# Two-layer conditioned transformer with differential attention, convolution, token mixing and an MLP

A Trainium2 kernel in Tile, and a series of changes to it. Each change is traced through the code, then its result is given.

The kernel keeps the residual x on chip and runs two layers, each a mixer (four heads of differential attention, two gated convolutions, two token-mixing blocks) followed by an MLP in two halves. The operands of the projections are split into a high and a low float32r part, and `mm3` adds three products in PSUM. Weights stream from wall in one fixed order: `refill()` loads and splits a block, `chunk()` hands out the oldest. `manual_schedule` keeps TensorE, ScalarE, VectorE and GpSimd in the order in which the code issues their work, and that order comes from a software clock: projections call `tick()`, and generators for attention, normalisation and modulation resume after the numbers of ticks given in `WAIT`. Semaphores follow from the issue order of reads and writes, and tiles of one tag share a fixed number of slots.

## The kernel

This version passes the check below.

~~~python
import heapq
import math
from contextlib import ExitStack
import concourse.bass as bass
import concourse.tile as tile
from concourse import mybir
from concourse._compat import with_exitstack
F32 = mybir.dt.float32
F32R = mybir.dt.float32r
AF = mybir.ActivationFunctionType
ALU = mybir.AluOpType
AX = mybir.AxisListType
P = 128
DM = 1024
KT = DM // P
DEPTH = 2
TP = 128
TS = 256
T = TP + TS
NH = 4
GRID_W = 64
EPS = 1e-6
FT = 4 * DM // P
HALF = FT // 2
NPRE = (3, 3)
PARTS = 4
WAIT = {
    "sums_up": (8, 7),
    "sums_down": (5, 0),
    "hid0": (1, 1),
    "hid1": (3, 3),
    "later": (4, 4),
    "later2": (4, 6),
    "spread": (2, 0),
    "final": (4, 3, 3, 3),
    "rstd": (3, 9),
    "at0": (1, 1),
    "at1": (2, 1),
    "at2": (3, 3),
    "at3": (2, 2),
    "at4": (5, 5),
    "at5": (1, 3),
    "at6": (4, 2),
    "at7": (2, 2),
    "at8": (2, 2),
    "at9": (2, 2),
    "at10": (3, 4),
    "at11": (1, 1),
    "at12": (1, 1),
    "k0": (1, 1),
    "k1": (5, 5),
    "k2": (1, 3),
    "q0": (1, 1),
    "q1": (5, 6),
    "q2": (1, 2),
    "fh0": (14, 16),
    "fh1": (2, 5),
    "fh2": (2, 2),
    "fh3": (5, 5),
    "cv0": (1, 3),
    "cv1": (2, 2),
    "cv2": (2, 3),
    "cm0": (1, 1),
    "sy": (2, 2),
    "normed": (3, 3),
    "wait_normed": (1, 28),
    "mix": (4, 4),
    "heads": (4, 1),
    "mods": (5, 0),
    "mods0": (2, 0),
    "sums": (7, 0),
    "sums0": (58, 0),
    "unit0": (24, 17),
    "head": (24, 24),
    "late": (0, 0),
    "unit": (8, 8),
}
GROUPS = ((0, 0, TP), (1, TP, T))
S_BMOD, S_NMIX, S_NMLP, S_SUBLN, S_CW, S_CB = 0, 48, 56, 64, 65, 71
S_LAYER = 73
S_FINAL = DEPTH * S_LAYER
S_ALL = S_FINAL + KT
Q0, K0, V0, GB0, GC0, XI0, U0, VS0 = 0, 512, 1024, 1536, 1792, 2048, 2304, 2560
TE = T + 2
@with_exitstack
def dit_kernel(ctx, tc, xT, cT, wmod, wmodT, wall, ck, cv, ws, lam, bs_in, small, rope, ident_in, yT, kT_out, v_out):
    nc = tc.nc
    const = ctx.enter_context(tc.tile_pool(name="const", bufs=1))
    wpool = ctx.enter_context(tc.tile_pool(name="wpool", bufs=1))
    work = ctx.enter_context(tc.tile_pool(name="work", bufs=2))
    ps = ctx.enter_context(tc.tile_pool(name="ps", bufs=1, space=bass.MemoryType.PSUM))
    ET = mybir.EngineType
    ctx.enter_context(tc.manual_schedule(engines={ET.PE, ET.Activation, ET.DVE, ET.Pool}))
    mm = nc.tensor.matmul
    ahead = wpool.tile([P, 1024], F32, tag="raw", name="raw", bufs=6)
    nc.sync.dma_start(ahead, wmod[0, 0])
    c_sb = const.tile([P, KT, 2], F32, name="c_sb")
    nc.sync.dma_start(c_sb, cT)
    ident = const.tile([P, P], F32, name="ident")
    x = const.tile([P, KT, T], F32, name="x")
    sm = const.tile([P, S_ALL], F32, name="sm")
    bs = const.tile([P, DEPTH, 2, P], F32, name="bs")
    rp = const.tile([P, 2, TS], F32, name="rp")
    ones_d = const.tile([P, P], F32, name="ones_d")
    nc.vector.memset(ones_d, 1.0 / DM)
    sel = const.tile([P, 2], F32, name="sel")
    sh = const.tile([P, KT, 32], F32, name="sh")
    nc.vector.memset(sh, 0.0)
    nc.scalar.preload_act_table_set("natural_log_exp_and_others")
    sct = const.tile([P, KT, 32], F32, name="sct")
    nc.vector.memset(sct, 0.0)
    se = const.tile([P, KT, 2], F32, name="se")
    nc.scalar.activation(se, c_sb, AF.Exp, scale=-1.0)
    nc.vector.tensor_scalar_add(se, se, 1.0)
    nc.vector.reciprocal(se, se)
    nc.vector.tensor_mul(sct[:, :, 0:2], c_sb, se)
    queue = []
    clock = [0, 0]
    def start(gen, delay=0):
        clock[1] += 1
        heapq.heappush(queue, (clock[0] + delay, clock[1], gen))
    def step():
        _, _, gen = heapq.heappop(queue)
        wait = next(gen, None)
        if wait is not None:
            start(gen, wait)
    def go(gen):
        wait = next(gen, None)
        if wait is not None:
            start(gen, wait)
    def tick(n=1):
        for _ in range(n):
            clock[0] += 1
            while queue and queue[0][0] <= clock[0]:
                step()
    def drain():
        while queue:
            clock[0] = max(clock[0], queue[0][0])
            step()
    def once(f, *args):
        f(*args)
        yield from ()
    def steps(gen, n, every):
        for i in range(n):
            next(gen, None)
            if i < n - 1:
                yield every
    ready = []
    state = {"chunk": 0}
    def raw_chunk(src):
        r = wpool.tile([P, 1024], F32, tag="raw", name="raw", bufs=6)
        nc.sync.dma_start(r, src)
        return r
    def refill(r=None):
        i = state["chunk"]
        if i == wall.shape[0]:
            return
        state["chunk"] = i + 1
        if r is None:
            r = raw_chunk(wall[i])
        hi = wpool.tile([P, 1024], F32R, tag="whi", name="whi", bufs=4)
        lo = wpool.tile([P, 1024], F32R, tag="wlo", name="wlo", bufs=4)
        ready.append((hi, lo))
        nc.scalar.copy(hi, r)
        yield 2
        nc.vector.tensor_sub(lo, r, hi.bitcast(F32))
    def chunk():
        return ready.pop(0)
    def acc_tile(name="acc"):
        return ps.tile([P, 512], F32, tag="acc", name=name, bufs=4)
    def misc_tile(name="misc"):
        return ps.tile([P, 512], F32, tag="misc", name=name, bufs=3)
    def temp(name):
        return work.tile([P, T], F32, name=name, tag="tA", bufs=4)
    def mm3(out, w, a, wsl, asl, first, last):
        (wh, wl), (ah, al) = w, a
        mm(out, wh[wsl], ah[asl], start=first, stop=False)
        mm(out, wh[wsl], al[asl], start=False, stop=False)
        mm(out, wl[wsl], ah[asl], start=False, stop=last)
    modv = [const.tile([P, 6, KT, 2], F32, name=f"modv{d}") for d in range(DEPTH)]
    amix = [const.tile([P, KT, 2], F32, name=f"amix{d}") for d in range(DEPTH)]
    amlp = [const.tile([P, KT, 2], F32, name=f"amlp{d}") for d in range(DEPTH)]
    def mod_done(d, v, base, dts=slice(0, KT)):
        def column(o):
            c = sm[:, d * S_LAYER + o + dts.start : d * S_LAYER + o + dts.stop]
            return c.unsqueeze(2).to_broadcast([P, dts.stop - dts.start, 2])
        nc.vector.tensor_add(modv[d][:, v, dts], base[:, dts], column(S_BMOD + v * KT))
        if v in (1, 4):
            nc.vector.scalar_tensor_tensor(
                (amix if v == 1 else amlp)[d][:, dts],
                modv[d][:, v, dts],
                1.0,
                column(S_NMIX if v == 1 else S_NMLP),
                ALU.add,
                ALU.mult,
            )
    def mod_products():
        for i, (d, v) in enumerate(MOD_PE):
            pm = ps.tile([P, 256], F32, tag="mod", name="pm", bufs=1)
            tr = work.tile([P, KT, 32], F32, name="tr", tag="rtmp", bufs=1)
            n = per = PARTS if i == 0 else 1
            width = 256 // n
            for f in range(n):
                own = slice(f * width, f * width + width)
                for q in range(KT // per):
                    w = ahead if (i, f, q) == (0, 0, 0) else raw_chunk(wmod[i, f * KT // per + q])
                    for k in range(per):
                        kt = q * per + k
                        for j in range(4):
                            mm(
                                pm[32 * j : 32 * j + 32, own],
                                sct[:, kt, :],
                                w[:, (4 * k + j) * width : (4 * k + j + 1) * width],
                                start=(kt == 0),
                                stop=(kt == KT - 1),
                            )
                    yield
                dts = slice(f * KT // n, (f + 1) * KT // n)
                nc.vector.transpose(tr[:, dts].rearrange("p a b -> p (a b)"), pm[:, own])
                mod_done(d, v, tr[:, :, 0:2], dts)
                yield
    hh = const.tile([P, KT, TE], F32R, name="hh")
    hl = const.tile([P, KT, TE], F32R, name="hl")
    cb = const.tile([P, 2, DM], F32, name="cb")
    rows = const.tile([P, 256], F32R, name="rows")
    pick = const.tile([P, 4, 2], F32R, name="pick")
    def spread_silu():
        part = work.tile([P, 2, KT, 32], F32, name="part", tag="e")
        hr = work.tile([P, KT, 2], F32R, name="hr", bufs=1)
        nc.gpsimd.memset(part[:, 0], 0.0)
        nc.scalar.copy(hr, sct[:, :, 0:2])
        nc.vector.tensor_copy(part[:, 0, :, 0:2], hr.bitcast(F32))
        nc.vector.tensor_sub(part[:, 0, :, 2:4], sct[:, :, 0:2], hr.bitcast(F32))
        nc.vector.transpose(*(part[:, i].rearrange("p a b -> p (a b)") for i in (1, 0)))
        nc.scalar.copy(rows, part[:, 1].rearrange("p a b -> p (a b)"))
        ident4 = ident.rearrange("p (j g) -> p j g", j=4)
        nc.vector.tensor_add(pick, ident4[:, :, 0:2], ident4[:, :, 2:4])
        nc.vector.reduce_sum(sel, ident.rearrange("p (j g) -> p g j", j=4)[:, 0:2], axis=AX.X)
        yield
        for g in range(2):
            out = cb[:, g].rearrange("p (k j c) -> p j k c", k=KT, j=4)
            for j in (0, 2):
                pb = misc_tile("pb")
                for i in range(2):
                    mm(pb[:, 256 * i : 256 * i + 256], pick[:, j + i, g : g + 1].to_broadcast([P, P]), rows, start=True, stop=True)
                nc.scalar.copy(out[:, j : j + 2], pb.rearrange("p (j k c) -> p j k c", j=2, k=KT))
                yield
    def mod_sums():
        for i, (d, v) in enumerate(MOD_DVE):
            mr = work.tile([P, KT, 2], F32, name="mr", bufs=2)
            for dt in range(KT):
                w = raw_chunk(wmodT[i, dt])
                for g in range(2):
                    junk = work.tile([P, DM], mybir.dt.bfloat16, name="junk", bufs=1)
                    nc.vector.scalar_tensor_tensor(
                        junk, w, 1.0, cb[:, g], ALU.mult, ALU.mult, accum_out=mr[:, dt, g : g + 1]
                    )
                    if (dt, g) == (KT - 1, 1):
                        mod_done(d, v, mr)
                    yield
    products = mod_products()
    sums = mod_sums()
    stat = {}
    def stat_tile(dt, eng=nc.gpsimd):
        sq = temp("sq")
        nc.scalar.activation(sq, x[:, dt, :], AF.Square)
        if dt == 0:
            stat["sq0"] = sq
        elif dt == 1:
            stat["acc"] = work.tile([P, T], F32, name="sacc", bufs=1)
            nc.vector.scalar_tensor_tensor(stat["acc"], stat["sq0"], 8.0 * EPS, sq, ALU.add, ALU.add)
        else:
            eng.tensor_add(stat["acc"], stat["acc"], sq)
    def rsqrt_refined(y, a, ms):
        nc.vector.tensor_mul(a, y, y)
        nc.vector.scalar_tensor_tensor(a, a, -0.5, ms, ALU.mult, ALU.mult)
        nc.vector.scalar_tensor_tensor(y, a, 1.5, y, ALU.add, ALU.mult)
    def rstd_of_x():
        pm = misc_tile("pstat")
        mm(pm[:, 0:T], ones_d, stat["acc"], start=True, stop=True)
        y = stat["rstd"] = work.tile([P, T], F32, name="rstd", bufs=1)
        yield 2
        nc.scalar.activation(y, pm[:, 0:T], AF.Ln)
        nc.scalar.activation(y, y, AF.Exp, scale=-0.5)
        yield 2
        a = work.tile([P, T], F32, name="rtmp", tag="rtmp", bufs=1)
        rsqrt_refined(y, a, pm[:, 0:T])
    def normed(scale, shift, every):
        def times(dt):
            t = temp("t")
            for g, a, b in GROUPS:
                nc.vector.scalar_tensor_tensor(
                    t[:, a:b], x[:, dt, a:b], scale[:, dt, g : g + 1], stat["rstd"][:, a:b], ALU.mult, ALU.mult
                )
            return t
        t = times(0)
        for dt in range(KT):
            for g, a, b in GROUPS:
                nc.scalar.activation(hh[:, dt, a:b], t[:, a:b], AF.Identity, bias=shift[:, dt, g : g + 1])
            ahead = times(dt + 1) if dt + 1 < KT else None
            for g, a, b in GROUPS:
                nc.vector.scalar_tensor_tensor(
                    hl[:, dt, a:b], t[:, a:b], shift[:, dt, g : g + 1], hh[:, dt, a:b].bitcast(F32),
                    ALU.add, ALU.subtract,
                )
            t = ahead
            if dt + 1 < KT:
                yield every
    def scaled_high(dt, scale):
        for g, a, b in GROUPS:
            nc.scalar.activation(hh[:, dt, a:b], x[:, dt, a:b], AF.Identity, scale=scale[:, dt, g : g + 1])
    def scaled_low(dt, scale):
        for g, a, b in GROUPS:
            nc.vector.scalar_tensor_tensor(
                hl[:, dt, a:b], x[:, dt, a:b], scale[:, dt, g : g + 1], hh[:, dt, a:b].bitcast(F32),
                ALU.mult, ALU.subtract,
            )
    def shift_columns(shift):
        nc.scalar.copy(hh[:, :, T:TE], shift)
        nc.vector.tensor_sub(hl[:, :, T:TE], shift, hh[:, :, T:TE].bitcast(F32))
    def residual(dt, pacc, gate):
        for g, a, b in GROUPS:
            nc.vector.scalar_tensor_tensor(
                x[:, dt, a:b], pacc[:, a:b], gate[:, dt, g : g + 1], x[:, dt, a:b], ALU.mult, ALU.add
            )
    def final_scale(dt, cols=slice(0, T)):
        xs = x[:, dt, cols]
        nc.scalar.activation(xs, xs, AF.Identity, scale=sm[:, S_FINAL + dt : S_FINAL + dt + 1])
    def finish_x(dt, pacc, gate, scale, last=False):
        residual(dt, pacc, gate)
        if scale is not None:
            yield 1
            scaled_high(dt, scale)
            yield 1
            scaled_low(dt, scale)
            stat_tile(dt)
        elif last:
            yield 1
            stat_tile(dt)
            final_scale(dt)
    def proj_tiles(a, n=1, cols=T, name="acc", order=tuple(range(KT)), later=0, make=acc_tile):
        w = [chunk() for _ in range(n)]
        pt = [make(name) for _ in range(n)]
        for i0, kt in enumerate(order):
            for i in range(n):
                mm3(pt[i][:, 0:cols], w[i], a, (slice(None), slice(kt * P, kt * P + P)),
                    (slice(None), kt, slice(0, cols)), i0 == 0, i0 == KT - 1)
                tick()
        for _ in range(n):
            start(refill(), later) if later else go(refill())
        return pt if n > 1 else pt[0]
    def proj_tokens(a, width):
        n = 512 // width
        acc = [acc_tile("nat") for _ in range(-(-3 // n))]
        out = [acc[i // n][:, i % n * width : (i % n + 1) * width] for i in range(3)]
        per = 1024 // width
        for c in range(KT // per):
            wh, wl = chunk()
            for i in range(per):
                kt = c * per + i
                cols = slice(i * width, i * width + width)
                for tt in range(T // P):
                    ah = a[0][:, kt, tt * P : tt * P + P]
                    al = a[1][:, kt, tt * P : tt * P + P]
                    o = out[tt]
                    mm(o, ah, wh[:, cols], start=(kt == 0 and tt % n == 0), stop=False)
                    mm(o, ah, wl[:, cols], start=False, stop=False)
                    mm(o, al, wh[:, cols], start=False, stop=(kt == KT - 1 and (tt % n == n - 1 or tt == 2)))
                    if width == 512 or tt < 2:
                        tick(1 if tt < 2 else 2)
            go(refill())
        return out
    def shift_products(raws, bias, t0, t1):
        n = t1 - t0
        pb = misc_tile("psh")
        for r in range(2):
            for j in range(4):
                kt = 4 * r + j
                mm(pb[32 * j : 32 * j + 32, 0 : n * P], sh[:, kt, :], raws[:, t0:t1, kt * P : kt * P + P],
                   start=(r == 0), stop=(r == 1))
        yield 2
        sb = work.tile([P, 512], F32, name="shb", tag="e")
        nc.scalar.copy(sb[:, 0 : n * P], pb[:, 0 : n * P])
        yield 2
        po = misc_tile("psb")
        for i in range(n):
            mm(po[:, 2 * i : 2 * i + 2], sb[:, i * P : i * P + P], sel, start=True, stop=True)
        yield 2
        nc.vector.tensor_copy(bias[:, t0:t1], po[:, 0 : 2 * n].rearrange("p (i g) -> p i g", g=2))
    z = const.tile([P, T + 3], F32, name="z")
    nc.gpsimd.memset(z, 0.0)
    ZSEG = ((0, TP, 1), (TP, T, 2))
    KSEG = ((0, 0, TP, 0), (1, TP, T, 2 * TP))
    neg_lam = const.tile([P, DEPTH], F32, name="neg_lam")
    subg = const.tile([P, DEPTH], F32, name="subg")
    def lambdas(d):
        li = 0.8 - 0.6 * math.exp(-0.3 * d)
        lv = work.tile([P, 4, 64], F32, name="lv", tag="e")
        nc.sync.dma_start(lv, lam[d])
        yield 2
        pr = work.tile([P, 2, 64], F32, name="lpr", bufs=1)
        nc.vector.tensor_mul(pr, lv[:, 0::2, :], lv[:, 1::2, :])
        s2 = work.tile([P, 2], F32, name="ls", bufs=1)
        nc.vector.reduce_sum(s2, pr, axis=AX.X)
        nc.scalar.activation(s2, s2, AF.Exp)
        yield 1
        nc.vector.tensor_sub(neg_lam[:, d : d + 1], s2[:, 1:2], s2[:, 0:1])
        nc.vector.tensor_scalar_add(neg_lam[:, d : d + 1], neg_lam[:, d : d + 1], -li)
        s = d * S_LAYER + S_SUBLN
        nc.vector.tensor_scalar_mul(subg[:, d : d + 1], sm[:, s : s + 1], 1.0 - li)
    for d in range(DEPTH):
        lay = d * S_LAYER
        wt = {name: waits[d] for name, waits in WAIT.items() if len(waits) == DEPTH}
        a = (hh, hl)
        bias = work.tile([P, 2 * NPRE[d], 2], F32, name=f"bias{d}", bufs=1)
        def evict(i):
            h = i // 2
            if i % 2 == 0:
                for g, s0, s1, off in KSEG:
                    nc.vector.tensor_mul(k_t[:, h, off : off + s1 - s0], pre[i][:, s0:s1], stat["rstd"][:, s0:s1])
            else:
                nc.vector.scalar_tensor_tensor(
                    q_t[:, h], pre[i][:, 0:T], 0.125, stat["rstd"], ALU.mult, ALU.mult
                )
        def mixer_tiles():
            mix = wpool.tile([P, HALF * T], F32, tag="hidL", name="mix")
            return (
                mix[:, 0:1152].rearrange("p (h t) -> p h t", h=3),
                mix[:, 1152:2688].rearrange("p (h t) -> p h t", h=3),
                mix[:, 2688:4224].rearrange("p (n c) -> p n c", n=3),
                mix[:, 4224:4736],
                mix[:, 4736:5248].rearrange("p (g t) -> p g t", g=NH),
                mix[:, 5248:6016].rearrange("p (n c) -> p n c", n=3),
            )
        if d == 0:
            raws = wpool.tile([P, 2 * NPRE[d], 1024], F32, tag="hidH", name="raws")
            w2 = [refill(raws[:, i]) for i in range(2 * NPRE[d])]
            spread = spread_silu()
            def load_raw(i):
                nc.sync.dma_start(raws[:, i], wall[i])
            def split(i):
                next(w2[i])
                next(w2[i], None)
            def scaled(dt):
                scaled_high(dt, amix[d])
                scaled_low(dt, amix[d])
            def load_x(dt):
                nc.sync.dma_start(x[:, dt], xT[:, dt])
            next(products)
            nc.sync.dma_start(sm, small)
            next(products)
            load_raw(0)
            load_x(0)
            load_x(1)
            for i in range(1, 4):
                load_raw(i)
            nc.sync.dma_start(ident, ident_in)
            next(w2[0])
            next(products)
            next(w2[0], None)
            for dt in range(2):
                scaled(dt)
            for i in range(1, 4):
                split(i)
            pre = [acc_tile("pkq") for _ in range(4)]
            w4 = [chunk() for _ in range(4)]
            def pre_step(j, kt):
                mm3(pre[j][:, 0:T], w4[j], a, (slice(None), slice(kt * P, kt * P + P)),
                    (slice(None), kt, slice(0, T)), kt == 0, kt == KT - 1)
                tick()
            for f in range(PARTS - 1):
                for s in range(8):
                    pre_step(s // 2, 2 * f + s % 2)
                    if s in ((5, 6), (0, 2), (0, 1))[f]:
                        next(products)
                for dt in (2 * f + 2, 2 * f + 3):
                    load_x(dt)
                if f == PARTS - 2:
                    for i in (4, 5):
                        load_raw(i)
                next(products)
                for dt in (2 * f + 2, 2 * f + 3):
                    scaled(dt)
                for dt in (2 * f, 2 * f + 1):
                    stat_tile(dt, eng=nc.vector)
                if f == 0:
                    next(spread)
            for dt in (KT - 2, KT - 1):
                stat_tile(dt, eng=nc.vector)
            def shifted():
                yield from steps(products, KT + 1, 2)
                nc.vector.tensor_copy(sh[:, :, 0:2], modv[0][:, 0])
                yield wt["wait_normed"]
                yield from normed(amix[d], modv[d][:, 0], wt["normed"])
            start(shifted(), 1)
            start(steps(spread, 4, 3), wt["spread"])
            start(rstd_of_x(), wt["rstd"])
            q_t, k_t, v_t, cv_t, wsT, vsn = mixer_tiles()
            for k in (4, 5):
                start(w2[k], 4 * k - 14)
            for i in range(4):
                start(once(evict, i), 10 + i)
            for j in range(4):
                for kt in (KT - 2, KT - 1):
                    pre_step(j, kt)
            for _ in range(2):
                start(refill(), wt["later2"])
            for i in (4, 5):
                pre.append(proj_tiles(a, 1, T, "pkq", later=wt["later"], make=misc_tile if i == 4 else acc_tile))
                evict(i)
        else:
            q_t, k_t, v_t, cv_t, wsT, vsn = mixer_tiles()
            start(rstd_of_x(), wt["rstd"])
            pre = proj_tiles(a, 2, TE, "pkq")
            def evict_all(i):
                nc.vector.tensor_copy(bias[:, i], pre[i][:, T:TE])
                evict(i)
            for i in range(2):
                start(once(evict_all, i), 1 + i)
            def norm_part():
                yield wt["wait_normed"]
                yield from normed(amix[d], modv[d][:, 0], wt["normed"])
            start(norm_part())
            for i in range(2, 2 * NPRE[d]):
                pre.append(proj_tiles(a, 1, TE, "pkq", later=wt["later"]))
                evict_all(i)
        def split_y(i, yf):
            nc.scalar.copy(y[:, 0, i], yf)
            yield wt["sy"]
            nc.vector.tensor_sub(y[:, 1, i], yf, y[:, 0, i].bitcast(F32))
        LO, HI = slice(0, 64), slice(64, 128)
        parts = {}
        def rope_apply(t):
            rt = work.tile([P, 2, TS], F32, name="rt", tag="rope", bufs=1)
            s, t1 = rt[:, 0], rt[:, 1]
            nc.vector.stream_shuffle(s, t, [(i + 16) % 32 for i in range(32)])
            nc.gpsimd.tensor_mul(t1, t, rp[:, 0])
            nc.gpsimd.tensor_mul(s, s, rp[:, 1])
            nc.gpsimd.tensor_add(t, t1, s)
        def keys(h):
            k = k_t[:, h % 3]
            nc.sync.dma_start(k[:, TP : 2 * TP], ck[d, h])
            nc.sync.dma_start(kT_out[d, h], k[:, 0:TP])
            yield wt["k0"]
            rope_apply(k[:, 2 * TP :])
            yield wt["k1"]
            kh = work.tile([P, 2, T], F32R, name="kh")
            kl = work.tile([P, T], F32R, name="kl")
            parts[h] = [kh, kl]
            for c, own in enumerate((LO, HI)):
                nc.scalar.copy(kh[own, c], k[own, TP:])
            yield wt["k2"]
            for c, (own, other) in enumerate(((LO, HI), (HI, LO))):
                nc.scalar.copy(kh[other, c], k[own, TP:])
                nc.vector.tensor_sub(kl[own], k[own, TP:], kh[own, c].bitcast(F32))
        def queries(h):
            q = q_t[:, h % 3]
            yield wt["q0"]
            rope_apply(q[:, TP:T])
            yield wt["q1"]
            qs = work.tile([P, 2, TS], F32R, name="qs")
            parts[h].append(qs)
            for c, own in enumerate((LO, HI)):
                nc.scalar.copy(qs[own, c], q[own, TP:T])
            yield wt["q2"]
            for c, (own, other) in enumerate(((LO, HI), (HI, LO))):
                nc.vector.tensor_sub(qs[other, c], q[own, TP:T], qs[own, c].bitcast(F32))
        def first_heads():
            for h in range(NPRE[d]):
                if h != 1:
                    if d == 0:
                        yield from shift_products(raws, bias, 2 * h, 2 * h + 4 - h)
                    qb = bias[:, 2 * h + 1 : 2 * h + 4 - h : 2]
                    nc.vector.tensor_scalar_mul(qb, qb, 0.125)
                if h == 2:
                    yield wt["fh0"]
                for g, s0, s1, off in KSEG:
                    kk = k_t[:, h, off : off + s1 - s0]
                    nc.scalar.activation(kk, kk, AF.Identity, bias=bias[:, 2 * h, g : g + 1])
                go(keys(h))
                yield wt["fh1"]
                for g, s0, s1, off in KSEG:
                    qq = q_t[:, h, s0:s1]
                    nc.scalar.activation(qq, qq, AF.Identity, bias=bias[:, 2 * h + 1, g : g + 1])
                yield wt["fh2"]
                go(queries(h))
                yield wt["fh3"]
        def later_heads():
            for h in range(NPRE[d], NH):
                pk = proj_tiles(a, name="pk")
                for g, s0, s1, off in KSEG:
                    nc.scalar.copy(k_t[:, h % 3, off : off + s1 - s0], pk[:, s0:s1])
                go(keys(h))
                pq = proj_tiles(a, name="pq")
                nc.scalar.mul(q_t[:, h % 3], pq[:, 0:T], 0.125)
                go(queries(h))
        at_tiles = {}
        def attention(h, u):
            nk = TP if u == 0 else T
            kh, kl, qs = parts[h]
            sc = [misc_tile("sc") for c in range(2)]
            for c in range(2):
                r = slice(64 * c, 64 * c + 64)
                if u == 0:
                    mm(sc[c][:, 0:TP], q_t[r, h % 3, 0:TP], k_t[r, h % 3, 0:TP], start=True, stop=True)
                else:
                    cols = slice((u - 1) * P, u * P)
                    mm(sc[c][:, 0:T], qs[:, c, cols], kh[:, c], start=True, stop=False)
                    mm(sc[c][:, 0:T], qs[r, c, cols], kl[r], start=False, stop=True)
            yield wt["at0"]
            nm = work.tile([P, 2], F32, name="nm")
            for c in range(2):
                nc.vector.tensor_reduce(nm[:, c : c + 1], sc[c][:, 0:nk], AX.X, ALU.max, negate=True)
            yield wt["at1"]
            e = work.tile([P, 2, T], F32, name="e", tag="e")
            s = work.tile([P, 2], F32, name="s")
            for c in range(2):
                nc.scalar.activation(
                    e[:, c, 0:nk], sc[c][:, 0:nk], AF.Exp, bias=nm[:, c : c + 1], accum_out=s[:, c : c + 1]
                )
            yield wt["at2"]
            nc.vector.reciprocal(s, s)
            nc.vector.tensor_scalar_mul(s[:, 1:2], s[:, 1:2], neg_lam[:, d : d + 1])
            nc.scalar.mul(e[:, 1, 0:nk], e[:, 1, 0:nk], s[:, 1:2])
            yield wt["at3"]
            nc.vector.scalar_tensor_tensor(e[:, 0, 0:nk], e[:, 0, 0:nk], s[:, 0:1], e[:, 1, 0:nk], ALU.mult, ALU.add)
            yield wt["at4"]
            pt = misc_tile("pt")
            for j in range(nk // P):
                nc.tensor.transpose(pt[:, j * P : j * P + P], e[:, 0, j * P : j * P + P], ident)
            yield wt["at5"]
            if u == 0:
                at_tiles[h] = (
                    work.tile([P, P], F32, name="atp"),
                    work.tile([P, 3, TS], F32, name="ats"),
                )
            atp, ats = at_tiles[h]
            if u == 0:
                nc.scalar.copy(atp, pt[:, 0:P])
            else:
                nc.scalar.copy(ats[:, :, (u - 1) * P : u * P], pt[:, 0:T].rearrange("p (j q) -> p j q", j=3))
            if u < 2:
                return
            yield wt["at6"]
            cols = slice(h * P, h * P + P)
            po = acc_tile("po")
            tiles = [(0, ((atp, v_t[:, 0, cols]),))]
            for i in range(2):
                vals = (cv_t[:, cols], v_t[:, 1, cols], v_t[:, 2, cols])
                tiles.append((i + 1, tuple((ats[:, j, i * P : i * P + P], vv) for j, vv in enumerate(vals))))
            for i, pairs in tiles:
                for j, (at, vv) in enumerate(pairs):
                    mm(po[:, i * P : i * P + P], at, vv, start=(j == 0), stop=(j == len(pairs) - 1))
            yield wt["at7"]
            o = work.tile([P, 3, P], F32, name="o", bufs=1)
            ms = work.tile([P, 3], F32, name="ms", bufs=1)
            for i in range(3):
                nc.scalar.activation(o[:, i], po[:, i * P : i * P + P], AF.Square, accum_out=ms[:, i : i + 1])
            yield wt["at8"]
            nc.vector.tensor_scalar(ms, ms, 1.0 / P, EPS, ALU.mult, ALU.add)
            r = work.tile([P, 3], F32, name="r", bufs=1)
            nc.scalar.activation(r, ms, AF.Ln)
            nc.scalar.activation(r, r, AF.Exp, scale=-0.5)
            yield wt["at9"]
            ra = work.tile([P, 3], F32, name="ra", bufs=1)
            rsqrt_refined(r, ra, ms)
            nc.vector.tensor_mul(
                o, po[:, 0:T].rearrange("p (i c) -> p i c", i=3), r.unsqueeze(2).to_broadcast([P, 3, P])
            )
            yield wt["at10"]
            pt = acc_tile("pot")
            for i in range(3):
                nc.tensor.transpose(pt[:, i * P : i * P + P], o[:, i], ident)
            yield wt["at11"]
            g = subg[:, d : d + 1]
            nc.scalar.activation(y[:, 0, h], pt[:, 0:T], AF.Identity, scale=g)
            yield wt["at12"]
            nc.vector.scalar_tensor_tensor(
                y[:, 1, h], pt[:, 0:T], g, y[:, 0, h].bitcast(F32), ALU.mult, ALU.subtract
            )
        def conv_input(ct, gc, px, cz):
            for s0, s1, off in ZSEG:
                nc.vector.tensor_mul(z[:, s0 + off : s1 + off], px[:, s0:s1], gc[:, s0:s1])
            yield wt["cv0"]
            w = lambda i: sm[:, lay + S_CW + 2 * i + ct : lay + S_CW + 2 * i + ct + 1]
            b = sm[:, lay + S_CB + ct : lay + S_CB + ct + 1]
            nc.scalar.activation(cz, z[:, 0 : T + 1], AF.Identity, bias=b, scale=w(0))
            yield wt["cv1"]
            for i in (1, 2):
                nc.vector.scalar_tensor_tensor(cz, z[:, i : T + 1 + i], w(i), cz, ALU.mult, ALU.add)
        def conv_output(ct, pb, cz):
            yf = temp("yf")
            for s0, s1, off in ZSEG:
                nc.vector.tensor_mul(yf[:, s0:s1], pb[:, s0:s1], cz[:, s0 + off - 1 : s1 + off - 1])
            yield wt["cv2"]
            yield from split_y(NH + ct, yf)
        def conv(ct):
            pg = proj_tiles(a, name="pgc")
            gc = work.tile([P, T], F32, name="gc", tag="tB", bufs=2)
            nc.scalar.copy(gc, pg[:, 0:T])
            px = proj_tiles(a, name="pxi")
            cz = work.tile([P, T + 1], F32, name="cz", tag="tB", bufs=2)
            go(conv_input(ct, gc, px, cz))
            pb = proj_tiles(a, name="pgb")
            go(conv_output(ct, pb, cz))
        def chunk_mix(ct, mx):
            pm = misc_tile("pmix")
            for g2 in range(2):
                g = 2 * ct + g2
                for i in range(3):
                    mm(pm[64 * g2 : 64 * g2 + 64, i * P : i * P + P], vsn[:, i, 64 * g : 64 * g + 64], wsT[:, g, :],
                       start=True, stop=True)
            yield wt["cm0"]
            nc.vector.tensor_add(
                mx, pm[:, 0:T].rearrange("p (a b) -> p a b", a=3),
                bs[:, d, ct].unsqueeze(1).to_broadcast([P, 3, P]),
            )
        def chunk_mlp(ct):
            mx = work.tile([P, 3, P], F32, name="mx", tag="tB", bufs=2)
            start(chunk_mix(ct, mx), wt["mix"])
            pu = proj_tiles(a, name="pu")
            yf = temp("yf")
            nc.vector.tensor_mul(yf, pu[:, 0:T], mx.rearrange("p a b -> p (a b)"))
            start(split_y(NH + 2 + ct, yf), 1)
        if d == 0:
            nc.sync.dma_start(rp, rope)
        nc.sync.dma_start(cv_t, cv[d])
        nc.sync.dma_start(wsT, ws[d])
        start(first_heads(), wt["heads"])
        if d == 0:
            nc.sync.dma_start(bs, bs_in)
            for i in range(DEPTH):
                start(lambdas(i), 4 + 4 * i)
            start(steps(products, 3 * KT + 3, wt["mods"]), wt["mods0"])
            start(steps(sums, 2 * KT, wt["sums"]), wt["sums0"])
        def units(h):
            for u in range(3):
                go(attention(h, u))
                yield wt["unit"]
        for h in range(NH):
            start(units(h), wt["unit0"] + wt["head"] * h + (wt["late"] if h > 1 else 0))
        nat = proj_tokens(a, 512)
        for i, pt in enumerate(nat):
            nc.scalar.copy(v_t[:, i, :], pt)
        nc.sync.dma_start(v_out[d], v_t[:, 0, :])
        y = wpool.tile([P, 2, KT, T], F32R, tag="hidH", name="y")
        conv(0)
        later_heads()
        conv(1)
        nat = proj_tokens(a, 256)
        for i, pt in enumerate(nat):
            nc.scalar.copy(vsn[:, i, :], pt)
        for ct in range(2):
            chunk_mlp(ct)
        shift_columns(modv[d][:, 3])
        ya = (y[:, 0], y[:, 1])
        for i0 in range(0, KT, 2):
            outs = proj_tiles(ya, 2, T, "po2", (4, 5, 6, 0, 1, 2, 7, 3))
            for i in range(2):
                go(finish_x(i0 + i, outs[i], modv[d][:, 2], amlp[d]))
        if d == 1:
            start(steps(sums, 2 * KT, wt["sums_up"]), 2)
        for f in range(2):
            if d == 0:
                start(steps(sums, 16, wt["sums_up"]), 2)
            ah = wpool.tile([P, HALF, T], F32R, tag="hidH", name="ah")
            al = wpool.tile([P, HALF, T], F32R, tag="hidL", name="al")
            def hidden(i, pt, wait=0):
                if wait:
                    yield wait
                r = temp("relu")
                ub = work.tile([P, 2], F32, name="ub")
                nc.vector.tensor_copy(ub, pt[:, T:TE])
                nc.vector.tensor_mul(r, pt[:, 0:T], stat["rstd"])
                yield wt["hid0"]
                for g, s0, s1 in GROUPS:
                    nc.scalar.activation(r[:, s0:s1], r[:, s0:s1], AF.Relu, bias=ub[:, g : g + 1])
                nc.scalar.activation(r, r, AF.Square)
                nc.scalar.copy(ah[:, i], r)
                yield wt["hid1"]
                nc.vector.tensor_sub(al[:, i], r, ah[:, i].bitcast(F32))
            if f == 0:
                pts = proj_tiles(a, 2, TE, "pup")
                go(rstd_of_x())
                for i, pt in enumerate(pts):
                    go(hidden(i, pt, 5 + 2 * i))
            for i in range(2 - 2 * f, HALF):
                go(hidden(i, proj_tiles(a, 1, TE, "pup")))
            last = f == 1 and d + 1 == DEPTH
            if f == 1 and not last:
                shift_columns(modv[d + 1][:, 0])
            if d == 0:
                start(steps(sums, 24, wt["sums_down"]), 2)
            def down(pt, w, c, cols):
                for k in range(8):
                    kt = c * 8 + k
                    mm3(pt[:, cols], w, (ah, al), (slice(None), slice(k * P, k * P + P)),
                        (slice(None), kt, cols), kt == 0, kt == HALF - 1)
                    tick()
            for dt in range(KT - 1 if last else KT):
                pt = acc_tile("pdn")
                for c in range(2):
                    down(pt, chunk(), c, slice(0, T))
                    go(refill())
                go(finish_x(dt, pt, modv[d][:, 5], amix[d + 1] if f == 1 and not last else None, last))
    gate = modv[DEPTH - 1][:, 5]
    y = work.tile([P, T], F32, name="rstd", bufs=1)
    newton = work.tile([P, T], F32, name="rtmp", tag="rtmp", bufs=1)
    def finish_part(dt, group, pt):
        g, a, b = group
        cols = slice(a, b)
        nc.vector.scalar_tensor_tensor(
            x[:, dt, cols], pt[:, cols], gate[:, dt, g : g + 1], x[:, dt, cols], ALU.mult, ALU.add
        )
        yield 1
        sq = temp("sq")
        nc.scalar.activation(sq[:, cols], x[:, dt, cols], AF.Square)
        yield wf[0]
        pm = misc_tile("pstat")
        mm(pm[:, cols], ones_d, stat["acc"][:, cols], start=True, stop=False)
        mm(pm[:, cols], ones_d, sq[:, cols], start=False, stop=True)
        yield wf[1]
        nc.scalar.activation(y[:, cols], pm[:, cols], AF.Ln)
        nc.scalar.activation(y[:, cols], y[:, cols], AF.Exp, scale=-0.5)
        final_scale(dt, cols)
        yield wf[2]
        rsqrt_refined(y[:, cols], newton[:, cols], pm[:, cols])
        for k in range(0, KT, 2):
            eng = nc.gpsimd if k == 4 else nc.vector
            xs = x[:, k : k + 2, cols]
            eng.tensor_mul(xs, xs, y[:, cols].unsqueeze(1).to_broadcast([P, 2, b - a]))
            nc.sync.dma_start(yT[k : k + 2, :, cols].rearrange("k p t -> p k t"), xs)
            yield wf[3]
    w = [chunk() for _ in range(2)]
    wf = WAIT["final"]
    for group in reversed(GROUPS):
        pt = acc_tile("pdn")
        for c in range(2):
            down(pt, w[c], c, slice(*group[1:]))
        go(finish_part(KT - 1, group, pt))
    drain()
MOD_PE = ((0, 1), (0, 0), (0, 2), (0, 3), (0, 4))
MOD_DVE = ((0, 5), (1, 1), (1, 0), (1, 2), (1, 3), (1, 4), (1, 5))
_OUTS = [((KT, P, T), "float32"), ((DEPTH, NH, P, TP), "float32"), ((DEPTH, TP, 512), "float32")]
def _tiles(w, cols):
    import numpy as np
    return np.ascontiguousarray(w[:, cols : cols + P].reshape(KT, P, P).transpose(1, 0, 2)).reshape(P, 1024)
def _pack(inp):
    import numpy as np
    A = {k: np.asarray(v) for k, v in inp.items()}
    xt = np.concatenate([A["x_prompt"][0], A["x_sample"][0]], 0).T
    out = {"xT": xt.reshape(KT, P, T).transpose(1, 0, 2)}
    out["cT"] = np.stack([A["c_ctx"], A["c"][0]], 1).reshape(KT, P, 2).transpose(1, 0, 2)
    wm = A["w_mod"].reshape(DEPTH, KT, P, 6, KT, 4, 32)
    mods = [wm[d, :, :, v].transpose(0, 1, 3, 2, 4).reshape(KT, P, 1024) for d, v in MOD_PE]
    d, v = MOD_PE[0]
    first = wm[d, :, :, v].reshape(KT // PARTS, PARTS, P, PARTS, KT // PARTS, 4, 32).transpose(3, 0, 2, 1, 5, 4, 6)
    mods[0] = first.reshape(KT, P, 1024)
    out["wmod"] = np.stack(mods)
    wm = A["w_mod"].reshape(DEPTH, DM, 6, KT, P)
    out["wmodT"] = np.stack([wm[d, :, v].transpose(1, 2, 0) for d, v in MOD_DVE])
    chunks = []
    for d in range(DEPTH):
        w = A["w_in"][d]
        kq = [_tiles(w, base + h * P) for h in range(NH) for base in (K0, Q0)]
        wv = w[:, V0 : V0 + 512].reshape(4, 2, P, 512).transpose(0, 2, 1, 3)
        convs = [[_tiles(w, base + ct * P) for base in (GC0, XI0, GB0)] for ct in range(2)]
        n = 2 * NPRE[d]
        chunks += kq[:n] + list(wv.reshape(4, P, 1024))
        chunks += convs[0] + kq[n:] + convs[1]
        wv = w[:, VS0 : VS0 + 256].reshape(2, 4, P, 256).transpose(0, 2, 1, 3)
        chunks += list(wv.reshape(2, P, 1024))
        for ct in range(2):
            chunks.append(_tiles(w, U0 + ct * P))
        for i in range(KT):
            chunks.append(_tiles(A["w_out"][d], i * P))
        for f in range(2):
            for i in range(HALF):
                chunks.append(_tiles(A["w_up"][d], (f * HALF + i) * P))
            for dt in range(KT):
                for c in range(2):
                    r0 = f * 2048 + c * 1024
                    chunks.append(_tiles(A["w_down"][d][r0 : r0 + 1024], dt * P))
    out["wall"] = np.stack(chunks)
    out["ck"] = A["cache_k"][0].transpose(0, 2, 3, 1)
    out["cv"] = A["cache_v"][0].reshape(DEPTH, P, 512)
    out["ws"] = A["w_s"].transpose(0, 3, 1, 2)
    small = np.zeros((P, S_ALL), np.float32)
    lam = np.stack([A[n] for n in ("lam_q1", "lam_k1", "lam_q2", "lam_k2")], 1)
    out["lam"] = np.broadcast_to(lam[:, None], (DEPTH, P, 4, 64))
    out["bs"] = np.repeat(A["b_s"].reshape(DEPTH, 2, 2, P), 64, 2).transpose(2, 0, 1, 3)
    col = lambda v: v.reshape(-1, P).T
    for d in range(DEPTH):
        o = d * S_LAYER
        small[:, o + S_BMOD : o + S_BMOD + 48] = col(A["b_mod"][d])
        small[:, o + S_NMIX : o + S_NMIX + 8] = col(A["norm_mix"][d])
        small[:, o + S_NMLP : o + S_NMLP + 8] = col(A["norm_mlp"][d])
        small[:, o + S_SUBLN] = A["subln"][d]
        small[:, o + S_CW : o + S_CW + 6] = col(A["conv_w"][d])
        small[:, o + S_CB : o + S_CB + 2] = col(A["conv_b"][d])
    small[:, S_FINAL:] = col(A["norm_final"])
    out["small"] = small
    inv = (10000.0 ** (-np.arange(0, 32, 2, dtype=np.float32) / np.float32(32))).astype(np.float32)
    tok = np.arange(TS)
    ang = np.stack([(tok // GRID_W).astype(np.float32)[None] * inv[:, None],
                    (tok % GRID_W).astype(np.float32)[None] * inv[:, None]])
    cos, sin = np.cos(ang), np.sin(ang)
    cs = np.stack([cos, cos], 1).reshape(64, TS)
    sn = np.stack([-sin, sin], 1).reshape(64, TS)
    out["rope"] = np.stack([np.tile(cs, (2, 1)), np.tile(sn, (2, 1))], 1).astype(np.float32)
    out["ident"] = np.eye(P, dtype=np.float32)
    return {k: np.ascontiguousarray(v) for k, v in out.items()}
def kernel(**inputs):
    import numpy as np
    import concourse.bacc as bacc
    from concourse.bass_utils import run_bass_kernel_spmd
    packed = _pack(inputs)
    nc = bacc.Bacc("TRN2", target_bir_lowering=False, num_devices=1, dynamic_dma_scratch_size=4096)
    arrays, args = {}, []
    for name, a in packed.items():
        arrays[f"in_{name}_dram"] = a
        args.append(nc.dram_tensor(f"in_{name}_dram", a.shape, mybir.dt.from_np(a.dtype), kind="ExternalInput").ap())
    for i, (shape, dtype) in enumerate(_OUTS):
        args.append(nc.dram_tensor(f"out_{i}_dram", shape, mybir.dt.from_np(np.dtype(dtype)), kind="ExternalOutput").ap())
    with tile.TileContext(nc) as tc:
        dit_kernel(tc, *args)
    r = run_bass_kernel_spmd(nc, [arrays], core_ids=[0]).results[0]
    y = r["out_0_dram"].reshape(DM, T).T
    y_prompt = np.ascontiguousarray(y[:TP])[None]
    y_sample = np.ascontiguousarray(y[TP:])[None]
    new_k = np.ascontiguousarray(r["out_1_dram"].transpose(0, 3, 1, 2))[None]
    new_v = r["out_2_dram"].reshape(1, DEPTH, TP, NH, P)
    return y_prompt, y_sample, new_k, new_v
~~~

## The check

Each version is built for the chip and then run in the instruction-level simulator with its race detector on. The run must end, and the outputs must be finite and agree with the reference within bounds. A version can fail by a data race (a PSUM bank conflict among them), a semaphore race, a deadlock, NaN or inf, wrong values, a read of memory that it has not written, or a refusal by the build. The simulator fills memory that was never written with NaN and refuses most reads of bytes that still belong to an earlier tile. Tile gives a tile its slot at its first write; tiles of one tag take their slots in the order in which the code first writes them, while other ready work may be reordered; a deadlock over slots is found when the kernel is built.

## Change 1, to the kernel above

~~~diff
--- before.py
+++ after.py
@@ -22,7 +22,7 @@
 EPS = 1e-6
 FT = 4 * DM // P
 HALF = FT // 2
-NPRE = (3, 3)
+NPRE = (3, 2)
 PARTS = 4
 WAIT = {
     "sums_up": (8, 7),
@@ -53,7 +53,7 @@
     "q0": (1, 1),
     "q1": (5, 6),
     "q2": (1, 2),
-    "fh0": (14, 16),
+    "fh0": (14, 14),
     "fh1": (2, 5),
     "fh2": (2, 2),
     "fh3": (5, 5),
@@ -63,16 +63,16 @@
     "cm0": (1, 1),
     "sy": (2, 2),
     "normed": (3, 3),
-    "wait_normed": (1, 28),
+    "wait_normed": (1, 12),
     "mix": (4, 4),
     "heads": (4, 1),
     "mods": (5, 0),
     "mods0": (2, 0),
     "sums": (7, 0),
     "sums0": (58, 0),
-    "unit0": (24, 17),
+    "unit0": (24, 24),
     "head": (24, 24),
-    "late": (0, 0),
+    "late": (0, 5),
     "unit": (8, 8),
 }
 GROUPS = ((0, 0, TP), (1, TP, T))
@@ -521,7 +521,7 @@
                 yield wt["wait_normed"]
                 yield from normed(amix[d], modv[d][:, 0], wt["normed"])
             start(norm_part())
-            for i in range(2, 2 * NPRE[d]):
+            for i in (2, 3):
                 pre.append(proj_tiles(a, 1, TE, "pkq", later=wt["later"]))
                 evict_all(i)
         def split_y(i, yf):
@@ -744,9 +744,11 @@
             nc.scalar.copy(v_t[:, i, :], pt)
         nc.sync.dma_start(v_out[d], v_t[:, 0, :])
         y = wpool.tile([P, 2, KT, T], F32R, tag="hidH", name="y")
-        conv(0)
+        if d == 0:
+            conv(0)
         later_heads()
-        conv(1)
+        for ct in range(1 - d, 2):
+            conv(ct)
         nat = proj_tokens(a, 256)
         for i, pt in enumerate(nat):
             nc.scalar.copy(vsn[:, i, :], pt)
@@ -867,7 +869,10 @@
         convs = [[_tiles(w, base + ct * P) for base in (GC0, XI0, GB0)] for ct in range(2)]
         n = 2 * NPRE[d]
         chunks += kq[:n] + list(wv.reshape(4, P, 1024))
-        chunks += convs[0] + kq[n:] + convs[1]
+        if d == 0:
+            chunks += convs[0] + kq[n:] + convs[1]
+        else:
+            chunks += kq[n:] + convs[0] + convs[1]
         wv = w[:, VS0 : VS0 + 256].reshape(2, 4, P, 256).transpose(0, 2, 1, 3)
         chunks += list(wv.reshape(2, P, 1024))
         for ct in range(2):
~~~

The change precomputes two heads instead of three in layer 1, puts both of that layer's convolutions after later_heads(), reorders wall to suit, and retimes several waits. Two things are to be checked: whether layer 1's normed() overwrites each hh and hl block after the last pkq read and before proj_tokens() reads it, and whether chunk() hands every projection its own block of wall.

Count ticks from layer 1's `proj_tiles(a, 2, TE, "pkq")`, which takes 16. `norm_part()` is popped at tick 17 and yields 12, so `normed()` writes block dt at tick 29 + 3*dt. Tile 3, the last pkq tile, reads block kt at clock 24 + kt, before the tick that follows: block 0 at 24 and block 1 at 25, against writes at 29 and 32. Its last read, at 31, precedes all the other writes. `proj_tokens(a, 512)` starts at clock 32 and spends 1 + 1 + 2 ticks per block, so it reads block kt from 32 + 4*kt, after 29 + 3*kt. Each write falls between its two readers.

`refill()` takes `state["chunk"]` and appends to `ready` in one step, so `chunk()` follows wall's index. With n = 4, layer 1's wall holds K0 Q0 K1 Q1, four value blocks, K2 Q2 K3 Q3, `convs[0]`, `convs[1]`. The calls are a pair, two singles, four in `proj_tokens`, pk and pq for heads 2 and 3, then `range(1 - d, 2)`, which is conv 0 and 1. Layer 0 keeps conv 0, head 3, conv 1 on both sides, so every block meets its projection. Counted from `start(first_heads(), wt["heads"])` in layer 1, `keys(3)` first writes kh at 62, two ticks before `attention(1, 2)` frees head 1's slot, but the TensorE work up to those matmuls at 64 needs no ScalarE result issued from 62 on, so no circle forms.

Verdict: it passes the check.

Result: the version passed the check.

## Change 2, to the kernel above

~~~diff
--- before.py
+++ after.py
@@ -521,7 +521,7 @@
                 yield wt["wait_normed"]
                 yield from normed(amix[d], modv[d][:, 0], wt["normed"])
             start(norm_part())
-            for i in range(2, 2 * NPRE[d]):
+            for i in (2, 3):
                 pre.append(proj_tiles(a, 1, TE, "pkq", later=wt["later"]))
                 evict_all(i)
         def split_y(i, yf):
~~~

The change makes layer 1's loop of single pkq projections run over tiles 2 and 3 only, with NPRE left at (3, 3). Two things are to be checked: whether everything first_heads() reads of k_t, q_t and bias for each of its heads has been written in layer 1, and whether chunk() still hands each later projection the block of wall meant for it.

In layer 1 `evict_all(i)` writes `bias[:, i]` and then k_t or q_t of head i // 2. It is started for i = 0 and 1, and the shortened loop calls it for 2 and 3, so bias rows 0 to 3 and heads 0 and 1 are filled. The tile itself has `2 * NPRE[d]` = 6 rows, and `first_heads()` still walks `range(NPRE[d])`, h = 0, 1, 2.

At h = 2 the first instruction is `nc.vector.tensor_scalar_mul(qb, qb, 0.125)` with `qb = bias[:, 2 * h + 1 : 2 * h + 4 - h : 2]`, that is row 5. Row 5 belongs to a tile with a tag of its own and has had no write, so VectorE reads unwritten bytes. The reads of `k_t[:, 2]` come only after `yield wt["fh0"]`, 16 ticks later.

Layer 1's wall still holds six key and query blocks and four are taken, so `proj_tokens` starts on K2 and every later block is off by two; `normed()`, due at tick 45, also misses `proj_tokens`, now at 32. Those faults alter values that are compared after the run has ended. The read of row 5 ends the run first.

Verdict: it reads memory that it has not written, or goes out of bounds.

Result: the version read memory that it had not written, or went out of bounds.

~~~text
RuntimeError: Attempt to read data for sbuf tensor bias1_4916 (id: 724) accessed memory that's uninitialized
~~~

## Change 3, to the kernel above

~~~diff
--- before.py
+++ after.py
@@ -63,7 +63,7 @@
     "cm0": (1, 1),
     "sy": (2, 2),
     "normed": (3, 3),
-    "wait_normed": (1, 28),
+    "wait_normed": (1, 12),
     "mix": (4, 4),
     "heads": (4, 1),
     "mods": (5, 0),
~~~

The change shortens layer 1's "wait_normed" from 28 ticks to 12 and leaves everything else as it was. Two things are to be checked: whether rstd_of_x() has finished refining stat["rstd"] before normed() first reads it, and whether every pkq projection of layer 1 has read its blocks of hh and hl before normed() overwrites them.

Count ticks from layer 1's `proj_tiles(a, 2, TE, "pkq")`. `rstd_of_x()` starts with delay 9, and its two yields of 2 put `rsqrt_refined` at tick 13. `norm_part()` is started at 16, popped at 17 and yields 12, so `normed()` first reads `stat["rstd"]` at tick 29. That place holds.

From 29 on, `normed()` rewrites block dt of hh and hl at tick 29 + 3*dt. The single pkq tiles run over `range(2, 2 * NPRE[d])`, i = 2 to 5, eight ticks each, and read block kt at clocks 16 + kt, 24 + kt, 32 + kt and 40 + kt. Tile 3 reads blocks 0 and 1 at 24 and 25, in time. Tile 4 reads them at 32 and 33, after the writes at 29 and 32, while its blocks 2 to 7 are still only scaled. Tile 5 meets blocks 0 to 5 rewritten (block 5 written at 44, read at 45) and blocks 6 and 7 old.

Both sums mix normalised and scaled blocks, and `evict` multiplies all of them by rstd again. Keys and queries of head 2 in layer 1 are wrong, and kT_out and the residual carry them on.

Verdict: it gives wrong values.

Result: the version gave wrong values.

~~~text
output 0 (1, 128, 1024): relative error 2.188e-01 (under 2e-2 is asked for); farthest at (0, 82, 411): 1.1080836057662964 for 24.954530715942383
output 1 (1, 256, 1024): relative error 2.464e-01 (under 2e-2 is asked for); farthest at (0, 10, 47): -9.965062141418457 for 9.80638599395752
output 2 (1, 2, 128, 4, 128): relative error 1.558e-01 (under 2e-2 is asked for); farthest at (0, 1, 113, 2, 106): -1.0940260887145996 for 3.92522931098938
output 3 (1, 2, 128, 4, 128): relative error 1.852e-06 (under 2e-2 is asked for); farthest at (0, 1, 73, 2, 1): -0.8594530820846558 for -0.8593990206718445
~~~

## Change 4, on top of change 1

This one passes the check and is taken as given; a later change starts from it.

~~~diff
--- before.py
+++ after.py
@@ -25,51 +25,51 @@
 NPRE = (3, 2)
 PARTS = 4
 WAIT = {
-    "sums_up": (8, 7),
+    "sums_up": (8, 8),
     "sums_down": (5, 0),
-    "hid0": (1, 1),
-    "hid1": (3, 3),
+    "hid0": (1, 3),
+    "hid1": (3, 4),
     "later": (4, 4),
     "later2": (4, 6),
-    "spread": (2, 0),
+    "spread": (1, 0),
     "final": (4, 3, 3, 3),
-    "rstd": (3, 9),
+    "rstd": (3, 10),
     "at0": (1, 1),
     "at1": (2, 1),
     "at2": (3, 3),
     "at3": (2, 2),
     "at4": (5, 5),
     "at5": (1, 3),
-    "at6": (4, 2),
-    "at7": (2, 2),
-    "at8": (2, 2),
+    "at6": (2, 2),
+    "at7": (3, 3),
+    "at8": (2, 3),
     "at9": (2, 2),
     "at10": (3, 4),
-    "at11": (1, 1),
-    "at12": (1, 1),
-    "k0": (1, 1),
-    "k1": (5, 5),
+    "at11": (2, 1),
+    "at12": (2, 3),
+    "k0": (1, 3),
+    "k1": (9, 6),
     "k2": (1, 3),
     "q0": (1, 1),
     "q1": (5, 6),
-    "q2": (1, 2),
-    "fh0": (14, 14),
+    "q2": (2, 4),
+    "fh0": (8, 14),
     "fh1": (2, 5),
     "fh2": (2, 2),
     "fh3": (5, 5),
-    "cv0": (1, 3),
+    "cv0": (1, 5),
     "cv1": (2, 2),
     "cv2": (2, 3),
     "cm0": (1, 1),
-    "sy": (2, 2),
+    "sy": (4, 1),
     "normed": (3, 3),
-    "wait_normed": (1, 12),
+    "wait_normed": (2, 12),
     "mix": (4, 4),
     "heads": (4, 1),
-    "mods": (5, 0),
-    "mods0": (2, 0),
+    "mods": (7, 0),
+    "mods0": (2, 1),
     "sums": (7, 0),
-    "sums0": (58, 0),
+    "sums0": (61, 1),
     "unit0": (24, 24),
     "head": (24, 24),
     "late": (0, 5),
@@ -214,7 +214,8 @@
                                 start=(kt == 0),
                                 stop=(kt == KT - 1),
                             )
-                    yield
+                    if n > 1 or q % 2 == 1:
+                        yield
                 dts = slice(f * KT // n, (f + 1) * KT // n)
                 nc.vector.transpose(tr[:, dts].rearrange("p a b -> p (a b)"), pm[:, own])
                 mod_done(d, v, tr[:, :, 0:2], dts)
@@ -391,6 +392,10 @@
     nc.gpsimd.memset(z, 0.0)
     ZSEG = ((0, TP, 1), (TP, T, 2))
     KSEG = ((0, 0, TP, 0), (1, TP, T, 2 * TP))
+    kl_t = [const.tile([P, 2, T], F32R, name=f"kl{i}") for i in range(2)]
+    qp_t = [const.tile([P, 2, TP], F32, name=f"qp{i}") for i in range(3)]
+    for t in (*kl_t, *qp_t):
+        nc.gpsimd.memset(t.bitcast(F32), 0.0)
     neg_lam = const.tile([P, DEPTH], F32, name="neg_lam")
     subg = const.tile([P, DEPTH], F32, name="subg")
     def lambdas(d):
@@ -488,7 +493,7 @@
             for dt in (KT - 2, KT - 1):
                 stat_tile(dt, eng=nc.vector)
             def shifted():
-                yield from steps(products, KT + 1, 2)
+                yield from steps(products, KT // 2 + 1, 4)
                 nc.vector.tensor_copy(sh[:, :, 0:2], modv[0][:, 0])
                 yield wt["wait_normed"]
                 yield from normed(amix[d], modv[d][:, 0], wt["normed"])
@@ -545,14 +550,14 @@
             rope_apply(k[:, 2 * TP :])
             yield wt["k1"]
             kh = work.tile([P, 2, T], F32R, name="kh")
-            kl = work.tile([P, T], F32R, name="kl")
+            kl = kl_t[h % 2]
             parts[h] = [kh, kl]
             for c, own in enumerate((LO, HI)):
                 nc.scalar.copy(kh[own, c], k[own, TP:])
             yield wt["k2"]
             for c, (own, other) in enumerate(((LO, HI), (HI, LO))):
                 nc.scalar.copy(kh[other, c], k[own, TP:])
-                nc.vector.tensor_sub(kl[own], k[own, TP:], kh[own, c].bitcast(F32))
+                nc.vector.tensor_sub(kl[own, c], k[own, TP:], kh[own, c].bitcast(F32))
         def queries(h):
             q = q_t[:, h % 3]
             yield wt["q0"]
@@ -579,9 +584,10 @@
                     nc.scalar.activation(kk, kk, AF.Identity, bias=bias[:, 2 * h, g : g + 1])
                 go(keys(h))
                 yield wt["fh1"]
-                for g, s0, s1, off in KSEG:
-                    qq = q_t[:, h, s0:s1]
-                    nc.scalar.activation(qq, qq, AF.Identity, bias=bias[:, 2 * h + 1, g : g + 1])
+                qb = bias[:, 2 * h + 1]
+                for c, own in enumerate((LO, HI)):
+                    nc.scalar.activation(qp_t[h % 3][own, c], q_t[own, h, 0:TP], AF.Identity, bias=qb[own, 0:1])
+                nc.scalar.activation(q_t[:, h, TP:T], q_t[:, h, TP:T], AF.Identity, bias=qb[:, 1:2])
                 yield wt["fh2"]
                 go(queries(h))
                 yield wt["fh3"]
@@ -592,7 +598,9 @@
                     nc.scalar.copy(k_t[:, h % 3, off : off + s1 - s0], pk[:, s0:s1])
                 go(keys(h))
                 pq = proj_tiles(a, name="pq")
-                nc.scalar.mul(q_t[:, h % 3], pq[:, 0:T], 0.125)
+                for c, own in enumerate((LO, HI)):
+                    nc.scalar.mul(qp_t[h % 3][own, c], pq[own, 0:TP], 0.125)
+                nc.scalar.mul(q_t[:, h % 3, TP:T], pq[:, TP:T], 0.125)
                 go(queries(h))
         at_tiles = {}
         def attention(h, u):
@@ -600,13 +608,12 @@
             kh, kl, qs = parts[h]
             sc = [misc_tile("sc") for c in range(2)]
             for c in range(2):
-                r = slice(64 * c, 64 * c + 64)
                 if u == 0:
-                    mm(sc[c][:, 0:TP], q_t[r, h % 3, 0:TP], k_t[r, h % 3, 0:TP], start=True, stop=True)
+                    mm(sc[c][:, 0:TP], qp_t[h % 3][:, c], k_t[:, h % 3, 0:TP], start=True, stop=True)
                 else:
                     cols = slice((u - 1) * P, u * P)
                     mm(sc[c][:, 0:T], qs[:, c, cols], kh[:, c], start=True, stop=False)
-                    mm(sc[c][:, 0:T], qs[r, c, cols], kl[r], start=False, stop=True)
+                    mm(sc[c][:, 0:T], qs[:, c, cols], kl[:, c], start=False, stop=True)
             yield wt["at0"]
             nm = work.tile([P, 2], F32, name="nm")
             for c in range(2):
@@ -731,7 +738,7 @@
             nc.sync.dma_start(bs, bs_in)
             for i in range(DEPTH):
                 start(lambdas(i), 4 + 4 * i)
-            start(steps(products, 3 * KT + 3, wt["mods"]), wt["mods0"])
+            start(steps(products, 3 * (KT // 2 + 1), wt["mods"]), wt["mods0"])
             start(steps(sums, 2 * KT, wt["sums"]), wt["sums0"])
         def units(h):
             for u in range(3):
~~~

## Change 5, to the kernel above

~~~diff
--- before.py
+++ after.py
@@ -744,9 +744,11 @@
             nc.scalar.copy(v_t[:, i, :], pt)
         nc.sync.dma_start(v_out[d], v_t[:, 0, :])
         y = wpool.tile([P, 2, KT, T], F32R, tag="hidH", name="y")
-        conv(0)
+        if d == 0:
+            conv(0)
         later_heads()
-        conv(1)
+        for ct in range(1 - d, 2):
+            conv(ct)
         nat = proj_tokens(a, 256)
         for i, pt in enumerate(nat):
             nc.scalar.copy(vsn[:, i, :], pt)
~~~

The change makes layer 1 run later_heads() before both convolutions, while layer 0 keeps its order and _pack is untouched. Two things are to be checked: whether the order in which layer 1 calls chunk() matches the order of blocks in wall, and whether keys(3) first writes its kh and kl only after attention() has issued its last reads of the tiles whose slots they take.

Layer 1 now takes blocks for pk and pq directly after the four value blocks, then for pgc, pxi, pgb. Its wall, with n = 6, still lists `convs[0]` before K3 and Q3. So pk would receive conv 0's GC0 block and pq its XI0 block. That fault alters values and would show after a run; slots are settled in the build.

Count ticks from `start(first_heads(), wt["heads"])` in layer 1. `later_heads()` now begins at 32, so `keys(3)` starts at 40 and first writes kh at 46, taking head 0's slot, last read by `attention(0, 2)` at 33. `first_heads()` reaches head 2 at 25, waits `fh0` = 16, and `keys(2)` first writes kh at 47. Heads 1 and 3 hold both slots.

Head 1's is freed by the matmuls of `attention(1, 2)` at 57. Before them on TensorE stand the `po` matmuls of `attention(0, 2)` at 50, reading ats, which ScalarE copies at 48, behind the waiting copy of 47. ScalarE is strict FIFO and matmuls start in program order (the Trainium skill, "PSUM — Partial Sum Buffer"), so the circle is closed. The refill copies queue there too, and raw fills up.

Verdict: it deadlocks.

Result: the version deadlocked.

~~~text
DeadlockException: Deadlock detected!
Tile raw_5941 (needed by I-5942, InstDMACopy from kernel.py::152) is waiting for a slot of tag 'raw' (without tag= or offset=, a tile's tag is its name) of pool 'wpool' (bufs=6); all of that tag's slots are held by raw_5521, raw_5621, raw_5686, raw_5743, raw_5823, raw_5884.
Tile kh_5512 (needed by I-5514, InstTensorCopy from kernel.py::551) is waiting for a slot of tag 'kh' (without tag= or offset=, a tile's tag is its name) of pool 'work' (bufs=2); all of that tag's slots are held by kh_5302, kh_5502.
If the tiles on a line above must be live at the same time, raise bufs= for their tag or give some of them another tag.
  line 927, in kernel: with tile.TileContext(nc) as tc:
~~~

## Change 6, to the kernel above

~~~diff
--- before.py
+++ after.py
@@ -867,7 +867,10 @@
         convs = [[_tiles(w, base + ct * P) for base in (GC0, XI0, GB0)] for ct in range(2)]
         n = 2 * NPRE[d]
         chunks += kq[:n] + list(wv.reshape(4, P, 1024))
-        chunks += convs[0] + kq[n:] + convs[1]
+        if d == 0:
+            chunks += convs[0] + kq[n:] + convs[1]
+        else:
+            chunks += kq[n:] + convs[0] + convs[1]
         wv = w[:, VS0 : VS0 + 256].reshape(2, 4, P, 256).transpose(0, 2, 1, 3)
         chunks += list(wv.reshape(2, P, 1024))
         for ct in range(2):
~~~

The change makes _pack place layer 1's remaining key and query blocks before both convolutions' blocks in wall, leaving the kernel function as it was. Two things are to be checked: whether conv(0) and later_heads() in layer 1 receive from chunk() the blocks their projections expect, and whether every projection after the reordered stretch still meets its own block.

One layer of wall holds 94 blocks, so layer 1's keys and queries of heads 0 to 2 are blocks 94 to 99 and the value blocks are 100 to 103. With n = 6, `kq[n:]` is K3, Q3, and blocks 104 to 108 are now K3, Q3, GC0, XI0, GB0 of conv 0. `refill()` numbers the blocks as it appends them, so `chunk()` hands them out in this order. The kernel still calls `conv(0)` and then `later_heads()`, that is pgc, pxi, pgb, pk, pq. So pgc multiplies by K3, pxi by Q3, pgb by GC0, pk by XI0 and pq by GB0; none of the five has its own block.

The two orders hold the same five blocks, so `conv(1)` starts at block 109 on both sides, and everything from there to the end of `w_down` meets its own weights.

All blocks have the shape [128, 1024], so the build and every access are legal. The damage is in the data: k_t of head 3, which `keys(3)` sends to `kT_out[1, 3]`, is a convolution projection, and the block `y[:, 0, 4]` that `conv(0)` fills is wrong, which reaches both parts of x.

Verdict: it gives wrong values.

Result: the version gave wrong values.

~~~text
output 0 (1, 128, 1024): relative error 3.015e-01 (under 2e-2 is asked for); farthest at (0, 4, 411): 21.922700881958008 for -3.0004072189331055
output 1 (1, 256, 1024): relative error 3.191e-01 (under 2e-2 is asked for); farthest at (0, 29, 478): 3.678633451461792 for -25.490211486816406
output 2 (1, 2, 128, 4, 128): relative error 5.057e-01 (under 2e-2 is asked for); farthest at (0, 1, 89, 3, 113): -4.482730388641357 for 12.942303657531738
output 3 (1, 2, 128, 4, 128): relative error 1.852e-06 (under 2e-2 is asked for); farthest at (0, 1, 73, 2, 1): -0.8594530820846558 for -0.8593990206718445
~~~

## Change 7, on top of change 1

~~~diff
--- before.py
+++ after.py
@@ -920,7 +920,7 @@
     import concourse.bacc as bacc
     from concourse.bass_utils import run_bass_kernel_spmd
     packed = _pack(inputs)
-    nc = bacc.Bacc("TRN2", target_bir_lowering=False, num_devices=1, dynamic_dma_scratch_size=4096)
+    nc = bacc.Bacc("TRN2", target_bir_lowering=False, num_devices=1)
     arrays, args = {}, []
     for name, a in packed.items():
         arrays[f"in_{name}_dram"] = a
~~~

The change drops the dynamic_dma_scratch_size=4096 argument, so that Bacc reserves its default DMA scratch. Two things are to be checked: whether the tiles of const, wpool and work still fit in the SBUF left in each partition beside that scratch, and whether every transfer, all issued through nc.sync.dma_start, works independently of the scratch size.

Per partition, const holds 56,748 bytes (x 12,288, hh and hl 24,704, cb 8,192, the rest 11,564). wpool holds six raw, four whi and four wlo slots of 4,096 and one slot each of 24,576 for hidH and hidL, 106,496 in all. work holds 46,964, of which tA, e, kh and ats take 6,144 each. The sum is 210,208 bytes, and 210,624 with every tile rounded up to a multiple of 32. The Trainium skill, "SBUF — State Buffer", gives 224 KiB active per partition and 16 KiB for the descriptor scratch, which leaves about 208 KiB. The tiles fit with about 2,200 to spare.

The weights, `load_x`, the caches, `kT_out`, `v_out` and `yT` all go through `nc.sync.dma_start`. The Trainium skill, "DMA: Bandwidth & Descriptors", makes a transfer issued from SP an HWDGE transfer and says that HWDGE has no descriptor ring in SBUF; the scratch holds the rings of transfers issued from GpSimd. GpSimd's work here is memsets and elementwise operations. A larger scratch therefore changes neither how a transfer is described nor when it ends, and the instruction order of the version it starts from stands.

Verdict: it passes the check.

Result: the version passed the check.

## Change 8, on top of change 7

~~~diff
--- before.py
+++ after.py
@@ -63,7 +63,7 @@
     "cm0": (1, 1),
     "sy": (2, 2),
     "normed": (3, 3),
-    "wait_normed": (1, 12),
+    "wait_normed": (1, 28),
     "mix": (4, 4),
     "heads": (4, 1),
     "mods": (5, 0),
~~~

The change lengthens layer 1's "wait_normed" from 12 ticks to 28, with two heads still precomputed in that layer. Two things are to be checked: whether all four pkq projections have read the scaled hh and hl before normed() overwrites them, and whether normed() has written each block of hh and hl before proj_tokens() reads that block.

Count ticks from layer 1's `proj_tiles(a, 2, TE, "pkq")`. The pair takes ticks 1 to 16 and the loop `for i in (2, 3)` ends at 32; its last read of a block is at clock 31. `norm_part()` is popped at 17 and now yields 28, so `normed()` writes block dt at tick 45 + 3*dt. All four pkq projections have read the scaled blocks by then, and that place holds.

`proj_tokens(a, 512)` starts at clock 32 with no other projection in between. It spends four ticks on a block and reads block kt at clocks 32 + 4*kt to 34 + 4*kt. Block 0 is read from 32 and written at 45; block 7 is read from 60 and written at 66. The write trails the read for all eight blocks.

The values are thus projected from x times amix, without rstd and without the shift, and `nc.scalar.copy(v_t[:, i, :], pt)` applies neither. Reads and writes are issued in a legal order, so nothing stops the run. `later_heads()` reads block kt from 64 + kt and finds it normalised. Layer 1's v_out is wrong, and attention carries its values into x.

Verdict: it gives wrong values.

Result: the version gave wrong values.

~~~text
output 0 (1, 128, 1024): relative error 4.234e-02 (under 2e-2 is asked for); farthest at (0, 39, 510): -3.847654104232788 for -0.17771896719932556
output 1 (1, 256, 1024): relative error 4.226e-04 (under 2e-2 is asked for); farthest at (0, 187, 499): -3.627304792404175 for -3.8892688751220703
output 2 (1, 2, 128, 4, 128): relative error 2.159e-06 (under 2e-2 is asked for); farthest at (0, 1, 35, 3, 36): 2.4136979579925537 for 2.4136109352111816
output 3 (1, 2, 128, 4, 128): relative error 1.277e+01 (under 2e-2 is asked for); farthest at (0, 1, 72, 3, 124): 279.76690673828125 for 14.132814407348633
~~~

## Change 9, on top of change 4

~~~diff
--- before.py
+++ after.py
@@ -52,12 +52,12 @@
     "k2": (1, 3),
     "q0": (1, 1),
     "q1": (5, 6),
-    "q2": (2, 4),
-    "fh0": (8, 14),
+    "q2": (1, 2),
+    "fh0": (14, 16),
     "fh1": (2, 5),
     "fh2": (2, 2),
     "fh3": (5, 5),
-    "cv0": (1, 5),
+    "cv0": (1, 3),
     "cv1": (2, 2),
     "cv2": (2, 3),
     "cm0": (1, 1),
~~~

The change sets "q2" to (1, 2), "fh0" to (14, 16) and layer 1's "cv0" to 3, moving when queries(), layer 0's third head and layer 1's convolutions are issued. Two things are to be checked: whether parts[2] and head 2's buffers are complete before attention() reads them in layer 0, and whether conv_input() has finished cz before conv_output() reads it.

Count ticks from `start(first_heads(), wt["heads"])` in layer 0. `first_heads()` starts at 4, and `shift_products` takes 6, so head 0 is at 10, head 1 at 19, head 2 at 28. The second `shift_products` ends at 34, and `fh0` = 14 puts `keys(2)` at 48. It first writes kh at 58 and completes kh and `kl_t[0]` at 59; `qp_t[2]` is written at 50. `queries(2)` starts at 52, appends qs at 58 and completes it at 59. Both generators are due at 58, but `keys(2)` was pushed at 49 and `queries(2)` at 53, and the heap breaks the tie by `clock[1]`, so `parts[h] = [kh, kl]` runs before `append`. `attention(2, 0)` starts at 24 + 48 = 72. Head 0's kh and `kl_t[0]` were last read at 40.

In `conv(ct)`, `conv_input` starts at a clock c, after pxi. Layer 1's `cv0` = 3 issues the first tap at c + 3 and `cv1` = 2 the other two at c + 5; in layer 0 these fall at c + 1 and c + 3. The pgb projection spends eight ticks, and `conv_output` starts at c + 8, so cz is complete. The next write of z comes at c + 24 or later.

Verdict: it passes the check.

Result: the version passed the check.
